# Two-layer trunk of RG-LRU, HGRN and S5 mixers with MLP

A Trainium2 kernel in Tile, and a series of changes to it. Each change is traced through the code, then its result is given.

The kernel runs two token streams, a with T = 528 and b with T = 272, through two layers of RG-LRU, HGRN and S5 mixers followed by a squared-ReLU MLP. Weights arrive by DMA and `wsplit` splits them into high and low parts, which `product` multiplies with split activations in three PSUM-accumulated matmuls per k. Temporaries come from tagged pools that `phase` opens and closes around each stage, and PSUM banks come from the tags in `banks`. S5 tables and mixer outputs that outlive a stage pass through DRAM tiles. Tile derives every semaphore from tile accesses, and a tile waits for a free slot of its tag at its first write.

## The inputs

The reference program's inputs, by name, type and shape:

~~~text
x_prompt: float32 [1, 512, 1024]
x_sample: float32 [1, 256, 1024]
meta_tokens: float32 [16, 1024]
norm_mix: float32 [2, 1024]
w_in: float32 [2, 1024, 2944]
conv_w: float32 [2, 4, 384]
conv_b: float32 [2, 384]
rg_wr: float32 [2, 2, 6, 64, 64]
rg_br: float32 [2, 2, 384]
rg_wi: float32 [2, 2, 6, 64, 64]
rg_bi: float32 [2, 2, 384]
rg_lambda: float32 [2, 2, 384]
hgrn_lb_logits: float32 [2, 2, 384]
s5_a_re: float32 [2, 2, 16, 64]
s5_a_im: float32 [2, 2, 16, 64]
s5_log_dt: float32 [2, 2, 16]
s5_b_re: float32 [2, 2, 16, 64, 16]
s5_b_im: float32 [2, 2, 16, 64, 16]
s5_c_re: float32 [2, 2, 16, 16, 64]
s5_c_im: float32 [2, 2, 16, 16, 64]
s5_d: float32 [2, 256]
s5_glu_w: float32 [2, 256, 256]
s5_glu_b: float32 [2, 256]
mix_gain: float32 [2, 1024]
w_out: float32 [2, 1024, 1024]
norm_mlp: float32 [2, 1024]
w_up: float32 [2, 1024, 4096]
w_down: float32 [2, 4096, 1024]
norm_final: float32 [1024]
~~~

## The kernel

This version passes the check below. Parts that the changes do not touch are left out, as marked.

~~~python
import math
from contextlib import ExitStack, contextmanager
import numpy as np
import concourse.bass as bass
import concourse.tile as tile
from concourse import mybir
F32 = mybir.dt.float32
F32R = mybir.dt.float32r
BF16 = mybir.dt.bfloat16
I32 = mybir.dt.int32
AF = mybir.ActivationFunctionType
ALU = mybir.AluOpType
MULT, ADD, SUB = ALU.mult, ALU.add, ALU.subtract
D = 1024
KD = 8
META = 16
L = 2
DFF = 4096
DIN = 2944
EPS = 1e-6
NTB = 66
XA, GA, XQ, XI, XFF, XFB, XG, XU = 0, 384, 768, 1152, 1536, 1920, 2304, 2688
TWO_PI = 2 * math.pi
MAGIC = 12582912.0
# ... lines 25 to 27 left out
GELU_C = 0.044715
ORDER = "hi0 hc0 ri0 rc0 gh0 hf0 hi1 hc1 ri1 rc1 gh1 hf1 hi2 hc2 ri2 rc2 gh2 hf2 si0 sc0 si1 sc1 sf fA fB fC"
def ap(t, off, dims):
    a = t[:] if not isinstance(t, bass.AP) else t
    return bass.AP(a.tensor, a.offset + off, [list(a.ap[0])] + [list(d) for d in dims])
def flat(a):
    names = " ".join("abcdefg"[: len(a.shape) - 1])
    return a.rearrange(f"p {names} -> p ({names})") if len(a.shape) > 2 else a
class Shared:
    def __init__(self, ctx, tc, ins, outs):
        self.tc, self.nc = tc, tc.nc
        self.ins, self.outs = ins, outs
        pool = lambda n, **k: ctx.enter_context(tc.tile_pool(name=n, bufs=1, **k))
        self.cp = pool("c")
        self.dp = pool("dr", space=bass.MemoryType.DRAM)
        self.pp = pool("ps", space=bass.MemoryType.PSUM)
        self.banks = dict(mm=3, hb=3, rb=2)
        self.n = 0
        self.pc = {}
class Stream:
    def __init__(self, ctx, g, name, side, x, y, nx):
        self.g, self.name, self.side = g, name, side
        self.xin, self.yout, self.nx = x, y, nx
        self.T = META + 128 * nx
        self.NC, self.NCH = 2 * nx, self.T // 8
        self.CH = [META + 64 * k for k in range(self.NC)]
        self.halves = tuple((c, min(256 + META * (c == 0), self.T - c), c) for c in range(0, self.T, 256 + META)[: nx // 2]) if nx > 2 else ((0, self.T, 0),)
        self.halves_last = tuple((META + c, 256, c) for c in range(0, self.T - META, 256))
        self.wp = ctx.enter_context(self.tc.tile_pool(name=name + "_w", bufs=1))
        self.op = ctx.enter_context(self.tc.tile_pool(name=name + "_o", bufs=1))
        self.ready = {}
    def __getattr__(self, k):
        return getattr(self.g, k)
    @contextmanager
    def phase(self, name, tags, tmp, bank):
        with ExitStack() as st:
            self.gp = {t: st.enter_context(self.tc.tile_pool(name=f"{self.name}{name}_{t}", bufs=1, side=self.side, reuse_waits="tile")) for t in tags}
            self.tags, self.tmp, self.bank = tags, tmp, bank
            yield
    def _t(self, pool, shape, dt, tag, bufs):
        self.g.n += 1
        return pool.tile(list(shape), dt, tag=tag, name=f"{tag}_{self.g.n}", bufs=bufs)
    def c(self, shape, tag, dt=F32):
        return self._t(self.cp, shape, dt, tag, 1)
    def t(self, tag, shape=None, dt=F32):
        tag = tag or self.tmp
        shape = shape or (128, self.T)
        assert math.prod(shape[1:]) <= self.tags[tag][0], (tag, shape)
        return self._t(self.gp[tag], shape, dt, tag, self.tags[tag][1])
    def s(self, shape=None, dt=F32):
        return self.t(None, shape, dt)
    @contextmanager
    def using(self, tmp, bank):
        was = self.tmp, self.bank
        self.tmp, self.bank = tmp, bank
        yield
        self.tmp, self.bank = was
    def ps(self, tag=None):
        tag = tag or self.bank
        return self._t(self.pp, (128, 512), F32, tag, self.banks[tag])
    def dram(self, shape, tag):
        return self._t(self.dp, shape, F32, tag, 1)
    def buffers(self):
        self.pbd = self.c((128, self.NC, 2, 64), self.name + "pbd")
        self.nc.gpsimd.memset(flat(self.pbd[:]), 0.0)
        self.hdr = [self.dram((128, self.T), f"{self.name}h{k}") for k in range(KD)]
        self.ydr = [self.dram((128, self.T), f"{self.name}y{k}") for k in range(KD)]
    def setup(self):
        nc, g = self.nc, self.g
        ident = g.ident = self.c((128, 128), "ident")
        nc.vector.memset(ident[:], 1.0)
        nc.gpsimd.affine_select(out=ident[:], in_=ident[:], pattern=[[-1, 128]], compare_op=ALU.is_equal, fill=0.0, base=0, channel_multiplier=1)
        g.ones = self.c((128, 1), "ones")
        nc.vector.memset(self.ones[:], 1.0)
        g.bones = self.c((128, 128), "bones")
        nc.vector.memset(self.bones[:], 0.0)
        for h in range(2):
            nc.vector.memset(self.bones[h * 64 : h * 64 + 64, h * 64 : h * 64 + 64], 1.0)
        g.zb = self.c((1, 2), "zb", BF16)
        nc.vector.memset(self.zb[:], 0.0)
        g.consts = {}
        for n, v in (("eps", EPS), ("eps4", 4 * EPS), ("eps16", 16 * EPS), ("halfpi", math.pi / 2)):
            self.consts[n] = t = self.c((128, 1), "k_" + n)
            nc.vector.memset(t[:], v)
        a, b = self.s((128, 64), I32), self.s((128, 64), I32)
        nc.gpsimd.iota(a[:], pattern=[[0, 64]], base=0, channel_multiplier=1)
        nc.gpsimd.iota(b[:], pattern=[[1, 64]], base=0, channel_multiplier=0)
        nc.vector.tensor_scalar(out=a[:], in0=a[:], scalar1=63, scalar2=None, op0=ALU.bitwise_and)
        nc.vector.tensor_tensor(out=a[:], in0=a[:], in1=b[:], op=ALU.bitwise_xor)
        g.masks = {}
        for m in (1, 2, 4, 8, 16, 32):
            mk = self.c((128, 64), f"mk{m}", I32)
            nc.vector.tensor_scalar(out=b[:], in0=a[:], scalar1=2 * m - 0.5, scalar2=None, op0=ALU.is_lt)
            nc.vector.tensor_scalar(out=mk[:], in0=a[:], scalar1=m - 0.5, scalar2=None, op0=ALU.is_gt)
            nc.vector.tensor_tensor(out=mk[:], in0=mk[:], in1=b[:], op=MULT)
            self.masks[m] = mk
        g.eye2 = self.c((32, 16), "eye2")
        nc.vector.tensor_tensor(out=self.eye2[:], in0=ident[0:32, 0:16], in1=ident[0:32, 16:32], op=ADD)
        g.sdr = [
            dict(E=self.dram((4, 2, 128, 2, 2, 128), f"E{l}"), F=self.dram((4, 2, 128, 2, 2, 128), f"F{l}"), W=self.dram((8, 32, 240), f"W{l}"), TB=self.dram((8, 128, 2, 2, NTB), f"TB{l}"), r8=self.c((128, 16), f"r8{l}"))
            for l in range(L)
        ]
    def params(self):
        nc, g, ident = self.nc, self.g, self.ident
        I = self.ins
# ... lines 133 to 140 left out
        r = self.s((16, 32))
        nc.sync.dma_start(r[:], I["s5_d"].rearrange("l (gp x) -> (l gp) x", x=32))
        ps = self.ps()
        nc.tensor.transpose(ps[0:32, 0:16], r[:], ident[0:16, 0:16])
# ... lines 145 to 149 left out
        for g2 in range(2):
            nc.sync.dma_start(ld[g2 : g2 + 1, :], I["s5_log_dt"].rearrange("l d (gp g2) -> g2 (l d gp)", g2=2)[g2 : g2 + 1])
        ps = self.ps()
        nc.tensor.matmul(ps[:, 0:32], sel[:], ld[:], start=True, stop=True)
# ... lines 154 to 192 left out
        for n in ("rg_br", "rg_bi", "s5_glu_b"):
            a = self.pc[n]
            self.half[n] = t = self.c((128, a.shape[1]), "h_" + n)
            nc.vector.tensor_scalar(out=t[:], in0=a, scalar1=0.5, scalar2=None, op0=MULT)
    def gate_weights(self, l, i):
        gw = self.t("gw", (128, 2, 2, 128))
        self.nc.gpsimd.memset(flat(gw[:]), 0.0)
        for g, n in ((0, "rg_wr"), (1, "rg_wi")):
            for par in range(2):
                r = slice(par * 64, par * 64 + 64)
                self.nc.sync.dma_start(gw[r, :, g, r], self.ins[n][l, :, 2 * i + par].rearrange("d k j -> k d j"))
        return gw
    def columns(self, n, group, q=None):
        nc = self.nc
# ... lines 207 to 209 left out
        for name, pat in group:
            a = self.ins[name]
            a = a.rearrange("l d (gp g2) p -> (l d gp) (g2 p)", g2=2) if pat is None else a.rearrange(pat, p=128)
            (q or nc.sync).dma_start(r[off : off + a.shape[0], :], a)
            where[name] = (off, a.shape[0])
            off += a.shape[0]
        ps = self.ps()
        nc.tensor.transpose(ps[:, 0:off], r[0:off, :], self.ident[0:off, 0:off])
        col = self.c((128, off), f"pc{n}")
        nc.scalar.activation(col[:], ps[:, 0:off], AF.Copy)
        for name, (o, w) in where.items():
            self.pc[name] = col[:, o : o + w]
    def load(self, first):
        nc, T = self.nc, self.T
        src = [(self.ins["meta_tokens"], META)]
        src += [(self.xin[0, i * 128 : i * 128 + 128], 128) for i in range(self.nx)]
        xs = []
        for a, n in src:
            xs.append((self.t("x", (n, D)), n))
            nc.sync.dma_start(xs[-1][0][:], a)
            if len(xs) == 3:
                self.fetch("w_in", 0, XFF)
        if first:
            first.columns(2, [("norm_mix", "l (k p) -> (l k) p")], nc.scalar)
        gain = self.pc["norm_mix"]
        h = [self.t("h") for _ in range(KD)]
        self.x = [(self._t(self.op, (128, T), F32R, f"xh{k}", 1), self._t(self.op, (128, T), F32R, f"xl{k}", 1)) for k in range(KD)]
        stat = [self.ps("hb") for _ in self.halves]
        sq = self.c((128, 8), self.name + "sq")
        for b, (c0, w, _) in enumerate(self.halves):
            sl = slice(c0, c0 + w)
            parts = ((0, 1, 2), (3, 4))[b]
            o = 0
            for i in parts:
                x, n = xs[i]
                junk = self.t("m", (n, D))
                nc.scalar.activation(junk[:], x[:], AF.Square, accum_out=sq[0:n, i : i + 1])
                nc.tensor.matmul(stat[b][:, o : o + n], ap(sq[0:n], i, [[0, 128]]), self.ident[0:n, 0:n], start=True, stop=True)
                o += n
            for k in range(KD):
                ps = self.ps("mm")
                o = 0
                for i in parts:
                    x, n = xs[i]
                    nc.tensor.transpose(ps[:, o : o + n], x[:, k * 128 : k * 128 + 128], self.ident[0:n, 0:n])
                    o += n
                gk = gain[:, k : k + 1]
                hi, lo = self.x[k]
                nc.scalar.activation(hi[:, sl], ps[:, 0:w], AF.Copy, scale=gk)
                nc.vector.scalar_tensor_tensor(out=lo[:, sl], in0=ps[:, 0:w], scalar=gk, in1=hi[:, sl].bitcast(F32), op0=MULT, op1=SUB)
                (nc.vector.tensor_copy, nc.scalar.copy)[k % 2](h[k][:, sl], ps[:, 0:w])
        if first:
            first.params()
        self.r1 = self._t(self.op, (128, T), F32, "r1", 1)
        self.rstd([(x[:, 0:w], c0, w) for x, (c0, w, _) in zip(stat, self.halves)], 1.0 / D, "eps", out=self.r1)
        for k in range(KD):
            nc.sync.dma_start(self.hdr[k][:], h[k][:])
    def final(self, m, t):
# ... lines 268 to 273 left out
        self.done.append(t)
        was, self.sq = self.sq, self.s((128, n))
        nc.scalar.activation(self.sq[:], t[:], AF.Square)
        if 0 < m < KD - 1:
            nc.gpsimd.tensor_tensor(out=self.sq[:], in0=self.sq[:], in1=was[:], op=ADD)
        def turn(i, b):
            ps = self.ps("hb")
            for k in range(4):
                nc.tensor.transpose(ps[:, k * 128 : k * 128 + 128], self.done[4 * b + k][:, i * 128 : i * 128 + 128], self.ident[:])
            return ps
        def put(i, b, o):
            (nc.sync, nc.scalar)[b].dma_start(self.yout[0, i * 128 : i * 128 + 128, b * 512 : b * 512 + 512], o[:])
# ... lines 286 to 290 left out
        if m == KD - 1:
            ps = self.ps("rb")
            for i in range(nt):
                for j, q in enumerate((was, self.sq)):
                    nc.tensor.matmul(ps[:, i : i + 1], q[:, i * 128 : i * 128 + 128], self.ones[:, 0:1], start=(j == 0), stop=(j == 1))
            st = self.t("t", (128, nt))
# ... lines 297 to 299 left out
            for i in range(nt):
# ... lines 301 to 306 left out
                put(i, 1, o)
    def split(self, k, y, gain, rs=None, n=None):
        nc, n = self.nc, n or self.T
        hi = self._t(self.op, (128, n), F32R, f"xh{k}", 1)
        lo = self._t(self.op, (128, n), F32R, f"xl{k}", 1)
        if rs is None:
            nc.scalar.activation(hi[:], y[:], AF.Copy, scale=gain)
            nc.vector.scalar_tensor_tensor(out=lo[:], in0=y[:], scalar=gain, in1=hi[:].bitcast(F32), op0=MULT, op1=SUB)
        else:
            nc.vector.scalar_tensor_tensor(out=y[:], in0=y[:], scalar=gain, in1=rs[:], op0=MULT, op1=MULT)
            nc.scalar.activation(hi[:], y[:], AF.Copy)
            nc.gpsimd.tensor_tensor(out=lo[:], in0=y[:], in1=hi[:].bitcast(F32), op=SUB)
        return hi, lo
    def sumsq(self, ys):
        nc = self.nc
        acc = None
        for y in ys:
            q = self.s()
            nc.scalar.activation(q[:], y[:], AF.Square)
            if acc is not None:
                nc.gpsimd.tensor_tensor(out=q[:], in0=q[:], in1=acc[:], op=ADD)
            acc = q
        return self.total(acc, self.halves)
    def total(self, acc, parts, w=None):
        out = []
        for c0, n, _ in parts:
            ps = self.ps()
            self.nc.tensor.matmul(ps[:, 0:n], ap(self.ones, 0, [[0, 128]]) if w is None else w[:], acc[:, c0 : c0 + n], start=True, stop=True)
            out.append((ps[:, 0:n], c0, n))
        return out
    def rstd(self, pss, scale, eps, out=None):
        r = out or self.s()
        for ps, c0, n in pss:
            self.nc.scalar.activation(r[:, c0 : c0 + n], ps, AF.Ln, scale=scale, bias=self.consts[eps][:])
        self.nc.scalar.activation(r[:], r[:], AF.Exp, scale=-0.5)
        return r
    def wsplit(self, raw):
        hi = self._t(self.wp, raw.shape, F32R, "wh", 2)
        lo = self._t(self.wp, raw.shape, F32R, "wl", 2)
        self.nc.scalar.activation(hi[:], raw, AF.Copy)
        self.nc.gpsimd.tensor_tensor(out=lo[:], in0=raw, in1=hi[:].bitcast(F32), op=SUB)
        return hi, lo
    def raw(self, shape):
        return self._t(self.wp, shape, F32, "wr", 3)
    def product(self, w, xs, halves, evac):
        nc = self.nc
        for b, (c0, n, o) in enumerate(halves):
            ps = self.ps("mm")
            last = len(xs) - 1
            for k, (xh, xl) in enumerate(xs):
                wh, wl = w[k]
                nc.tensor.matmul(ps[:, 0:n], wh, xh[:, c0 : c0 + n], start=(k == 0), stop=False)
                nc.tensor.matmul(ps[:, 0:n], wh, xl[:, c0 : c0 + n], start=False, stop=False)
                nc.tensor.matmul(ps[:, 0:n], wl, xh[:, c0 : c0 + n], start=False, stop=(k == last))
            evac(b, ps[:, 0:n])
    def fetch(self, name, l, c):
        key = name, l, c
        if key not in self.ready:
            raw = self.raw((128, KD, 128))
            self.nc.sync.dma_start(raw[:], self.ins[name][l].rearrange("(k p) f -> p k f", p=128)[:, :, c : c + 128])
            hi, lo = self.wsplit(raw[:])
            self.ready[key] = [(hi[:, k], lo[:, k]) for k in range(KD)]
        return self.ready[key]
    def project(self, l, cols, evacs):
        for c, ev in zip(cols, evacs):
            self.product(self.fetch("w_in", l, c), self.x, self.halves, ev)
    def scaled(self, out):
        def ev(b, ps):
            c0, n, _ = self.halves[b]
            sl = slice(c0, c0 + n)
            self.nc.vector.tensor_tensor(out=out[:, sl], in0=ps, in1=self.r1[:, sl], op=MULT)
        return ev
    def gelu(self, x):
        nc = self.nc
        u = self.s()
        nc.scalar.activation(u[:], x[:], AF.Square)
        nc.vector.scalar_tensor_tensor(out=u[:], in0=u[:], scalar=1.0 / GELU_C, in1=x[:], op0=ADD, op1=MULT)
        nc.scalar.activation(u[:], u[:], AF.Tanh, scale=math.sqrt(2.0 / math.pi) * GELU_C)
        nc.vector.scalar_tensor_tensor(out=x[:], in0=u[:], scalar=1.0, in1=x[:], op0=ADD, op1=MULT)
    def rglru_in(self, l, i):
        nc, T = self.nc, self.T
        xp = self.s((128, T + 3))
        for c0, n in ((0, 2), (T + 2, 1)):
            nc.gpsimd.memset(xp[:, c0 : c0 + n], 0.0)
        gw = self.gate_weights(l, i)
        def ev(b, ps):
            c0, n, _ = self.halves[b]
            nc.vector.tensor_tensor(out=xp[:, c0 + 2 : c0 + 2 + n], in0=ps, in1=self.r1[:, c0 : c0 + n], op=MULT)
        g = self.s()
        self.project(l, (XA + 128 * i, GA + 128 * i), (ev, self.scaled(g)))
        return xp, g, gw
    def rglru(self, l, i, xp, g, gw):
        nc, W = self.nc, self.T
        cw = lambda j: self.pc["conv_w"][:, (l * 4 + j) * 3 + i : (l * 4 + j) * 3 + i + 1]
        xc = self.s()
        nc.scalar.activation(xc[:], xp[:, 0:W], AF.Identity, scale=cw(0), bias=self.pc["conv_b"][:, l * 3 + i : l * 3 + i + 1])
# ... lines 403 to 405 left out
        for d in range(2):
            c = (l * 2 + d) * 3 + i
            col = lambda t: t[:, c : c + 1]
            t = [self.s((128, W)) for _ in range(2)]
            for gi, b in ((0, "rg_br"), (1, "rg_bi")):
                for c0, n, _ in self.halves:
                    ps = self.ps()
                    nc.tensor.matmul(ps[:, 0:n], gw[:, d, gi], xc[:, c0 : c0 + n], start=True, stop=True)
                    nc.scalar.activation(t[gi][:, c0 : c0 + n], ps[:, 0:n], AF.Tanh, scale=0.5, bias=col(self.half[b]))
            a, q = self.s((128, W)), self.s((128, W))
# ... lines 416 to 422 left out
        self.gelu(g)
        hs = []
        for d in range(2):
            (a, q), t = aq[d], ts[d]
            with self.tc.issue_after(before.ins):
                nc.scalar.activation(q[:], q[:], AF.Sqrt)
            nc.vector.tensor_tensor(out=q[:], in0=q[:], in1=t[1][:], op=MULT)
# ... lines 430 to 432 left out
            else:
                rev = lambda x: ap(x, W - 1, [[-1, W]])
                nc.vector.tensor_tensor_scan(out=rev(hh), data0=rev(a), data1=rev(q), initial=0.0, op0=MULT, op1=ADD)
            hs.append(hh)
        nc.gpsimd.tensor_tensor(out=hs[0][:], in0=hs[0][:], in1=hs[1][:], op=ADD)
        nc.vector.tensor_tensor(out=g[:], in0=g[:], in1=hs[0][:], op=MULT)
        return g
    def hgrn_in(self, l, i):
        nc, T = self.nc, self.T
        FP, K2, Q, V = self.t("hd", (128, 2, T)), self.t("hd", (128, 2, T)), self.s(), self.s()
        self.project(l, (XFF + 128 * i, XFB + 128 * i), [self.scaled(K2[:, d]) for d in range(2)])
        for d in range(2):
# ... lines 445 to 454 left out
    def to_tokens(self, src, dst, dstm):
        nc, w = self.nc, 128 * self.nx
        ps = self.ps()
        for k in range(self.nx):
            nc.tensor.transpose(ps[:, k * 128 : k * 128 + 128], src[:, META + 128 * k : META + 128 * k + 128], self.ident[:])
        pm, o = (ps, w) if w < 512 else (None, 0)
        if dstm is not None:
            pm = pm or self.ps()
            nc.tensor.transpose(pm[0:META, o : o + 128], src[:, 0:META], self.ident[:])
        nc.scalar.activation(flat(dst[:]), ps[:, 0:w], AF.Copy)
        if dstm is not None:
            nc.scalar.activation(dstm[:], pm[0:META, o : o + 128], AF.Copy)
# ... lines 467 to 484 left out
    def hgrn(self, l, FP, K2, Q, V):
# ... lines 486 to 488 left out
        K = self.s()
# ... lines 490 to 492 left out
        QF = self.t("hd", (128, 2, T))
# ... lines 494 to 511 left out
        SB = self.t("hd", (128, 2, n, 64))
# ... lines 513 to 539 left out
        O = self.s()
# ... lines 541 to 568 left out
    def hgrn_gate(self, l, i):
        nc = self.nc
        g, t = self.s(), self.s()
        self.project(l, [XG + 128 * i], [self.scaled(g)])
        nc.scalar.activation(t[:], g[:], AF.Tanh, scale=0.5)
        nc.vector.scalar_tensor_tensor(out=g[:], in0=t[:], scalar=1.0, in1=g[:], op0=ADD, op1=MULT)
        return g
    def s5_setup(self, l):
# ... lines 577 to 581 left out
        BRI = self.s((128, 2, 16, 16))
# ... lines 583 to 586 left out
        def sm(w):
            if pools[1] + w > 576:
                pools[:] = [self.s((128, 576)), 0]
            pools[1] += w
            return pools[0][:, pools[1] - w : pools[1]]
        def cmul(o, a, b, t, tt=tt):
            tt(out=t[0], in0=a[1], in1=b[1], op=MULT)
            tt(out=t[1], in0=a[0], in1=b[1], op=MULT)
            tt(out=o[1], in0=a[1], in1=b[0], op=MULT)
            tt(out=o[0], in0=a[0], in1=b[0], op=MULT)
            tt(out=o[0], in0=o[0], in1=t[0], op=SUB)
            tt(out=o[1], in0=o[1], in1=t[1], op=ADD)
# ... lines 599 to 614 left out
        PW = self.s((128, 2, 16, 9))
# ... lines 616 to 673 left out
        CL = self.s((128, 4, 2, 64))
# ... lines 675 to 680 left out
        BD = [self.s((128, 2, 8, 32)) for _ in range(2)]
# ... lines 682 to 687 left out
        CT = self.s((128, 4, 128))
# ... lines 689 to 692 left out
        for qd in range(4):
            pt = self.ps()
            for d in range(2):
                g0 = 8 * d + 2 * qd
                pwr = lambda ri, n0, st, n: ap(PW, ri * 144 + g0 * 9 + n0, [[9, 2], [st, n], [0, 16]])
                EN, tE = self.s((128, 2, 2, 8, 16)), self.s((128, 2, 2, 8, 16))
                p = [pwr(i, 7 * d, 1 - 2 * d, 8) for i in range(2)]
# ... lines 700 to 709 left out
                ET = self.s((128, 2, 2, 128))
# ... lines 711 to 726 left out
    def s5_in(self, l, ft):
        x = self.s()
        self.project(l, [XU + 128 * ft], [self.scaled(x)])
        return x
    def s5(self, l, ft, XUt):
        nc, dr, N = self.nc, self.sdr[l], self.NCH
        tt = nc.vector.tensor_tensor
        ng = min(4, self.tags[self.tmp][0] // 128)
        X = [self.s((N, ng, 8, 16)) for _ in range(8 // ng)]
        for b in range(2):
# ... lines 737 to 741 left out
        ZT = [self.s((N, ng, 8, 16)) for _ in range(8 // ng)]
        for gq in range(4):
            gp = ft * 4 + gq
            UT, TB = self.s((128, 256)), self.s((128, 2, 2, NTB))
            TT = UT[:].rearrange("p (g f) -> p g f", g=2)
            U = self.t("su", (128, 2, N))
            if ng == 4:
                E, F = (self.s((128, 2, 2, 128)) for _ in range(2))
                e, f = ([x[:, d] for d in range(2)] for x in (E, F))
                nc.sync.dma_start(flat(E[:]).rearrange("p (d x) -> p d x", d=2), dr["E"][gp // 2, :, :, gp % 2].rearrange("d p r f -> p d (r f)"))
            else:
                e, f = ([self.s((128, 2, 128)) for _ in range(2)] for _ in range(2))
                for d in range(2):
                    nc.sync.dma_start(flat(e[d][:]), dr["E"][gp // 2, d, :, gp % 2].rearrange("p r f -> p (r f)"))
            ps = self.ps()
            for g2 in range(2):
                g = gq * 2 + g2
                nc.tensor.transpose(ps[:, g2 * N : g2 * N + N], flat(X[g // ng][:, g % ng]), self.ident[0:N, 0:N])
            nc.scalar.activation(flat(U[:]), ps[:, 0 : 2 * N], AF.Copy)
            nc.sync.dma_start(flat(TB[:]), flat(dr["TB"][gp]))
            if ng == 4:
                nc.sync.dma_start(flat(F[:]).rearrange("p (d x) -> p d x", d=2), dr["F"][gp // 2, :, :, gp % 2].rearrange("d p r f -> p d (r f)"))
            else:
                for d in range(2):
                    nc.sync.dma_start(flat(f[d][:]), dr["F"][gp // 2, d, :, gp % 2].rearrange("p r f -> p (r f)"))
            w = dr["W"][gp]
            for g2 in range(2):
                nc.sync.dma_start(TT[:, g2], bass.AP(w.tensor, w.offset + g2 * 16 * 240, [[16, 8], [240, 16], [1, 128]]))
            AB = [self.s((128, 2, 2, N)) for _ in range(2)]
            ps = self.ps()
            for d in range(2):
                for ri in range(2):
                    for g2 in range(2):
                        nc.tensor.matmul(ps[g2 * 64 : g2 * 64 + 64, (d * 2 + ri) * N : (d * 2 + ri) * N + N], e[d][:, ri, g2 * 64 : g2 * 64 + 64], U[:, g2], start=True, stop=True)
            o = lambda t, o, s1: ap(t, o, [[2 * N, 2], [s1, 2], [1, N]])
            tb = lambda i: ap(TB, i * 2 * NTB, [[NTB, 2], [0, 2], [1, N]])
            tt(out=o(AB[0], 0, N), in0=o(ps, 0, N), in1=tb(0), op=MULT)
            tt(out=o(AB[1], 0, N), in0=o(ps, N, -N), in1=tb(1), op=MULT)
            v = lambda t, o: ap(t, o, [[2 * N, 2], [1, N]])
            nc.gpsimd.tensor_tensor(out=v(AB[0], 0), in0=v(AB[0], 0), in1=v(AB[1], 0), op=ADD)
            nc.gpsimd.tensor_tensor(out=v(AB[0], N), in0=v(AB[0], N), in1=v(AB[1], N), op=SUB)
            GH = [self.s((128, 2, 2, N)) for _ in range(2)]
            for d in range(2):
                for ri in range(2):
                    x = (d * 2 + ri) * N
                    sc = lambda t: ap(t, x, [[1, N]]) if d == 0 else ap(t, x + N - 1, [[-1, N]])
                    nc.vector.tensor_tensor_scan(out=sc(GH[0]), data0=ap(dr["r8"], 8 * d + gp, [[0, N]]), data1=sc(AB[0]), initial=0.0, op0=MULT, op1=ADD)
            tt(out=o(AB[0], 0, N), in0=o(GH[0], 0, N), in1=tb(0), op=MULT)
            tt(out=o(AB[1], 0, N), in0=o(GH[0], N, -N), in1=tb(1), op=MULT)
            for d in range(2):
                for ri, op in ((0, SUB), (1, ADD)):
                    x = (d * 2 + ri) * N
                    sh = lambda t: ap(t, x + d, [[1, N - 1]])
                    nc.gpsimd.tensor_tensor(out=ap(GH[1], x + 1 - d, [[1, N - 1]]), in0=sh(AB[0]), in1=sh(AB[1]), op=op)
                nc.gpsimd.memset(ap(GH[1], d * 2 * N + (0, N - 1)[d], [[N, 2]]), 0.0)
            for g2 in range(2):
                ps = self.ps()
# ... lines 799 to 801 left out
                for d in range(2):
                    for ri in range(2):
                        nc.tensor.matmul(out, GH[1][r, d, ri], f[d][r, ri], start=False, stop=(d == 1 and ri == 1))
                for b, zt in enumerate(ZT):
                    nc.scalar.activation(zt[:, :, gq * 2 + g2], ps[0:N, b * ng * 16 : b * ng * 16 + ng * 16].rearrange("p (j h) -> p j h", j=ng), AF.Copy)
# ... lines 807 to 815 left out
    def s5_glu(self, l, Z):
        nc = self.nc
        gw = [self.s((128, 256)) for _ in range(2)]
        for k in range(2):
            nc.sync.dma_start(gw[k][:], self.ins["s5_glu_w"][l, k * 128 : k * 128 + 128])
        ys = []
        for m in range(2):
            t = self.s()
            for c0, n, _ in self.halves:
                ps = self.ps()
                for k in range(2):
                    nc.tensor.matmul(ps[:, 0:n], gw[k][:, m * 128 : m * 128 + 128], Z[k][:, c0 : c0 + n], start=(k == 0), stop=(k == 1))
                nc.scalar.activation(t[:, c0 : c0 + n], ps[:, 0:n], AF.Tanh, scale=0.25, bias=self.half["s5_glu_b"][:, l * 2 + m : l * 2 + m + 1])
            ys.append(t)
        for t, z in zip(ys, Z):
            nc.vector.scalar_tensor_tensor(out=t[:], in0=t[:], scalar=1.0, in1=z[:], op0=ADD, op1=MULT)
        return ys
    def norm_in(self, l, h):
        gain = self.pc["norm_mix"]
        self.x = [self.split(k, h[k], gain[:, l * KD + k : l * KD + k + 1]) for k in range(KD)]
        self.fetch("w_in", l, XFF)
        pss = self.sumsq(h)
        self.r1 = self._t(self.op, (128, self.T), F32, "r1", 1)
        self.rstd(pss, 1.0 / D, "eps", out=self.r1)
        for k in range(KD):
            self.nc.sync.dma_start(self.hdr[k][:], h[k][:])
    def mix(self, l):
        nc = self.nc
        got = {}
        def finish(k0, nk):
            ys = []
            for k in range(k0, k0 + nk):
                ys.append(self.s())
                nc.sync.dma_start(ys[-1][:], self.ydr[k][:])
            r = self.rstd(self.sumsq(ys), 1.0 / (128 * nk), "eps4" if k0 == 3 else "eps16")
            for k, y in enumerate(ys, k0):
                self.x[k] = self.split(k, y, self.pc["mix_gain"][:, l * KD + k : l * KD + k + 1], r)
        keep = lambda k, y: nc.sync.dma_start(self.ydr[k][:], y[:])
        def step(op, i):
            if op == "hi":
                got["h", i] = self.hgrn_in(l, i)
            elif op == "hc":
                got["o", i] = self.hgrn(l, *got["h", i])
            elif op == "gh":
                got["g", i] = self.hgrn_gate(l, i)
            elif op == "hf":
                o = got["o", i]
                nc.vector.tensor_tensor(out=o[:], in0=o[:], in1=got["g", i][:], op=MULT)
                keep(3 + i, o)
            elif op == "ri":
                got["r", i] = self.rglru_in(l, i)
            elif op == "rc":
                keep(i, self.rglru(l, i, *got["r", i]))
            elif op == "si":
                got["s", i] = self.s5_in(l, i)
            elif op == "sc":
                got["z", i] = self.s5(l, i, got["s", i])
            elif op == "sf":
                for j, y in enumerate(self.s5_glu(l, [got["z", 0], got["z", 1]])):
                    keep(6 + j, y)
        for w in ORDER.split():
            tag = "hs" if w[0] == "h" or w in ("gh0", "gh1", "gh2", "fB") else "ss" if w[0] == "s" and "ss" in self.tags else "rs"
            with self.using(tag, "hb" if tag == "hs" else "rb"):
                if w[0] == "f":
                    finish(*dict(fA=(0, 3), fB=(3, 3), fC=(6, 2))[w])
                else:
                    step(w[:2], int(w[2:] or 0))
    def mix_out(self, l):
        nc = self.nc
        n, halves = (self.T, self.halves) if l < L - 1 else (128 * self.nx, self.halves_last)
        new = []
        src = self.ins["w_out"][l].rearrange("(k p) f -> p k f", p=128)
        for m in range(KD):
            raw = self.raw((128, KD, 128))
            nc.sync.dma_start(raw[:], src[:, :, m * 128 : m * 128 + 128])
            hi, lo = self.wsplit(raw[:])
            t, res = self.t("h", (128, n)), self.s((128, n))
            nc.sync.dma_start(res[:], self.hdr[m][:, self.T - n : self.T])
            def ev(b, ps, t=t, res=res):
                c0, w, o = halves[b]
                nc.vector.tensor_tensor(out=t[:, o : o + w], in0=ps, in1=res[:, o : o + w], op=ADD)
            self.product([(hi[:, k], lo[:, k]) for k in range(KD)], self.x, halves, ev)
            new.append(t)
        return new
    def mlp(self, l, h):
        nc = self.nc
        n = h[0].shape[1]
        halves = self.halves if n == self.T else tuple((o, w, o) for _, w, o in self.halves_last)
        self.x = [self.split(k, h[k], self.pc["norm_mlp"][:, l * KD + k : l * KD + k + 1], n=n) for k in range(KD)]
        self.fetch("w_up", l, 0)
        down = self.ins["w_down"][l]
        NB = 8
# ... lines 908 to 914 left out
                    def ev(bb, ps, t=t):
                        sl = slice(halves[bb][0], halves[bb][0] + halves[bb][1])
                        nc.scalar.activation(t[:, sl], ps, AF.Relu)
                        nc.vector.tensor_tensor(out=t[:, sl], in0=t[:, sl], in1=ps, op=MULT)
# ... lines 919 to 924 left out
        def downs(b, us):
            for mq in range(2):
                for mp in range(2):
                    raw = self.raw((128, 4, 256))
                    c0 = mq * 512 + mp * 256
                    nc.sync.dma_start(raw[:], down[b * 512 : b * 512 + 512, c0 : c0 + 256].rearrange("(k p) f -> p k f", p=128))
                    hi, lo = self.wsplit(raw[:])
                    for mi in range(2):
                        m = mq * 4 + mp * 2 + mi
                        ms_ = slice(mi * 128, mi * 128 + 128)
                        def ev(bb, ps, t=h[m]):
                            sl = slice(halves[bb][0], halves[bb][0] + halves[bb][1])
                            nc.vector.tensor_tensor(out=t[:, sl], in0=ps, in1=t[:, sl], op=ADD)
                        self.product([(hi[:, k, ms_], lo[:, k, ms_]) for k in range(4)], us, halves, ev)
                        if b == NB - 1:
                            nc.vector.tensor_tensor(out=h[m][:], in0=h[m][:], in1=r2[:], op=MULT)
                            if l == L - 1:
                                self.final(m, h[m])
# ... lines 943 to 949 left out
        pss = self.total(acc, halves)
        ms, r2 = self.s((128, n)), self._t(self.op, (128, n), F32, "r1", 1)
        for ps, c0, w in pss:
            nc.vector.tensor_scalar(out=ms[:, c0 : c0 + w], in0=ps, scalar1=1.0 / D, scalar2=EPS, op0=MULT, op1=ADD)
        for t in h:
            nc.vector.tensor_tensor(out=t[:], in0=t[:], in1=ms[:], op=MULT)
        nc.vector.reciprocal(r2[:], ms[:])
        for b in range(NB):
            nxt = ups(b + 1) if b + 1 < NB else None
            downs(b, us)
            us = nxt
        return h
    def mixers(self, l, **k):
        U = self.T + 3
        with self.phase(f"m{l}", {t: (dict(gw=512, hm=128, hn=32, su=2 * self.NCH, hd=2 * self.T).get(t, U), n) for t, n in k.items()}, "rs", "rb"):
            self.mix(l)
    def feed(self, l, **k):
        with self.phase(f"f{l}", {t: (dict(u=2 * self.T, t=512).get(t, self.T), n) for t, n in k.items()}, "m", "rb"):
            h = self.mlp(l, self.mix_out(l))
            if l + 1 < L:
                self.norm_in(l + 1, h)
MIX_A = dict(gw=2, hm=3, hn=4, su=2, hd=5, hs=9, rs=13)
MIX_B = dict(gw=2, hm=3, hn=4, su=2, hd=5, hs=9, rs=12, ss=18)
def trunk_kernel(tc, ins, outs):
    with ExitStack() as ctx:
        g = Shared(ctx, tc, ins, outs)
        a = Stream(ctx, g, "a", "left", ins["x_prompt"], outs[0], 4)
        b = Stream(ctx, g, "b", "right", ins["x_sample"], outs[1], 2)
        with a.phase("s0", dict(p=(10752, 1), t=(576, 11)), "t", "rb"):
            a.setup()
            a.buffers()
            b.buffers()
            with b.phase("i", dict(x=(D, 3), m=(D, 2), h=(b.T, 8)), "m", "rb"):
                b.load(a)
            a.s5_setup(0)
        b.mixers(0, **MIX_B)
        with a.phase("i", dict(x=(D, 5), m=(D, 1), h=(a.T, 8)), "m", "rb"):
            a.load(None)
        a.mixers(0, **MIX_A)
        b.feed(0, h=8, m=3, u=6)
        with a.phase("s1", dict(p=(10752, 1), t=(576, 11)), "t", "rb"):
            a.s5_setup(1)
        b.mixers(1, **MIX_B)
        a.feed(0, h=8, m=3, u=6)
        a.mixers(1, **MIX_A)
        b.feed(1, h=8, m=3, u=6, t=6)
        a.feed(1, h=8, m=3, u=6, t=9)
_INS = [
    "x_prompt", "x_sample", "meta_tokens", "norm_mix", "w_in", "conv_w", "conv_b", "rg_wr", "rg_br", "rg_wi", "rg_bi", "rg_lambda",
    "hgrn_lb_logits", "s5_a_re", "s5_a_im", "s5_log_dt", "s5_b_re", "s5_b_im", "s5_c_re", "s5_c_im", "s5_d", "s5_glu_w", "s5_glu_b",
    "mix_gain", "w_out", "norm_mlp", "w_up", "w_down", "norm_final",
]
_OUTS = [((1, 512, 1024), "float32"), ((1, 256, 1024), "float32")]
def kernel(**inputs):
    import concourse.bacc as _bacc
    import concourse.tile as _tile
    from concourse import mybir as _mybir
    from concourse.bass_utils import run_bass_kernel_spmd as _run
    nc = _bacc.Bacc("TRN2", target_bir_lowering=False, num_devices=1)
    arrays, ins, outs = {}, {}, []
    for name in _INS:
        a = np.ascontiguousarray(inputs[name])
        arrays[f"in_{name}_dram"] = a
        ins[name] = nc.dram_tensor(f"in_{name}_dram", a.shape, _mybir.dt.from_np(a.dtype), kind="ExternalInput").ap()
    for i, (shape, dtype) in enumerate(_OUTS):
        outs.append(nc.dram_tensor(f"out_{i}_dram", shape, _mybir.dt.from_np(np.dtype(dtype)), kind="ExternalOutput").ap())
    with _tile.TileContext(nc, schedule_with_timeline_sim=True) as tc:
        trunk_kernel(tc, ins, outs)
    r = _run(nc, [arrays], core_ids=[0])
    return tuple(r.results[0][f"out_{i}_dram"] for i in range(len(_OUTS)))
~~~

## The check

Each version is built for the chip and then run in the instruction-level simulator with its race detector on. The run must end, and the outputs must be finite and agree with the reference within bounds. A version can fail by a data race (a PSUM bank conflict among them), a semaphore race, a deadlock, NaN or inf, wrong values, a read of memory that it has not written, or a refusal by the build. The simulator fills memory that was never written with NaN and refuses most reads of bytes that still belong to an earlier tile. Tile gives a tile its slot at its first write; tiles of one tag take their slots in the order in which the code first writes them, while other ready work may be reordered; a deadlock over slots is found when the kernel is built.

## Change 1, to the kernel above

~~~diff
--- before.py
+++ after.py
@@ -39,6 +39,7 @@
         self.ins, self.outs = ins, outs
         pool = lambda n, **k: ctx.enter_context(tc.tile_pool(name=n, bufs=1, **k))
         self.cp = pool("c")
+        self.wp = pool("w")
         self.dp = pool("dr", space=bass.MemoryType.DRAM)
         self.pp = pool("ps", space=bass.MemoryType.PSUM)
         self.banks = dict(mm=3, hb=3, rb=2)
@@ -53,7 +54,6 @@
         self.CH = [META + 64 * k for k in range(self.NC)]
         self.halves = tuple((c, min(256 + META * (c == 0), self.T - c), c) for c in range(0, self.T, 256 + META)[: nx // 2]) if nx > 2 else ((0, self.T, 0),)
         self.halves_last = tuple((META + c, 256, c) for c in range(0, self.T - META, 256))
-        self.wp = ctx.enter_context(self.tc.tile_pool(name=name + "_w", bufs=1))
         self.op = ctx.enter_context(self.tc.tile_pool(name=name + "_o", bufs=1))
         self.ready = {}
     def __getattr__(self, k):
@@ -341,13 +341,13 @@
         self.nc.scalar.activation(r[:], r[:], AF.Exp, scale=-0.5)
         return r
     def wsplit(self, raw):
-        hi = self._t(self.wp, raw.shape, F32R, "wh", 2)
-        lo = self._t(self.wp, raw.shape, F32R, "wl", 2)
+        hi = self._t(self.wp, raw.shape, F32R, "wh", 3)
+        lo = self._t(self.wp, raw.shape, F32R, "wl", 3)
         self.nc.scalar.activation(hi[:], raw, AF.Copy)
         self.nc.gpsimd.tensor_tensor(out=lo[:], in0=raw, in1=hi[:].bitcast(F32), op=SUB)
         return hi, lo
     def raw(self, shape):
-        return self._t(self.wp, shape, F32, "wr", 3)
+        return self._t(self.wp, shape, F32, "wr", 4)
     def product(self, w, xs, halves, evac):
         nc = self.nc
         for b, (c0, n, o) in enumerate(halves):
@@ -767,7 +767,8 @@
             w = dr["W"][gp]
             for g2 in range(2):
                 nc.sync.dma_start(TT[:, g2], bass.AP(w.tensor, w.offset + g2 * 16 * 240, [[16, 8], [240, 16], [1, 128]]))
-            AB = [self.s((128, 2, 2, N)) for _ in range(2)]
+            AB = self.s((128, 2, 2, 2, N))
+            AB = AB[:, 0], AB[:, 1]
             ps = self.ps()
             for d in range(2):
                 for ri in range(2):
@@ -780,7 +781,8 @@
             v = lambda t, o: ap(t, o, [[2 * N, 2], [1, N]])
             nc.gpsimd.tensor_tensor(out=v(AB[0], 0), in0=v(AB[0], 0), in1=v(AB[1], 0), op=ADD)
             nc.gpsimd.tensor_tensor(out=v(AB[0], N), in0=v(AB[0], N), in1=v(AB[1], N), op=SUB)
-            GH = [self.s((128, 2, 2, N)) for _ in range(2)]
+            GH = self.s((128, 2, 2, 2, N))
+            GH = GH[:, 0], GH[:, 1]
             for d in range(2):
                 for ri in range(2):
                     x = (d * 2 + ri) * N
@@ -969,7 +971,7 @@
             if l + 1 < L:
                 self.norm_in(l + 1, h)
 MIX_A = dict(gw=2, hm=3, hn=4, su=2, hd=5, hs=9, rs=13)
-MIX_B = dict(gw=2, hm=3, hn=4, su=2, hd=5, hs=9, rs=12, ss=18)
+MIX_B = dict(gw=2, hm=3, hn=4, su=2, hd=5, hs=9, rs=15)
 def trunk_kernel(tc, ins, outs):
     with ExitStack() as ctx:
         g = Shared(ctx, tc, ins, outs)
~~~

The change moves the weight pool to `Shared` with deeper `wr`, `wh` and `wl` rings, packs each `AB` and `GH` pair into one tile, and drops `ss` from `MIX_B` for `rs=15`. Two things are to be checked: whether stream b's `s5` never needs more than fifteen `rs` slots at once, and whether both streams' weight tiles, prefetches included, can share one `wp` without a circular wait.

Stream b's `rs` tag is 275 columns wide, so `ng` is 2 and `s5` makes four `X` and four `ZT`. The packed `AB` and `GH` need 8 × 34 = 272 columns each, inside the `assert` in `t`. `X[g // ng]` is read only at gq = g // 2. The fullest point is `sc1` at gq = 1 before its transposes finish: the kept `z`, three `X`, four `ZT`, `UT`, `TB`, two `e` and two `f`, fourteen. When `AB` and `GH` are written, `X[1]` and both `e` are spent, so the count is 1 + 2 + 4 + 2 + 2 + 1 + 1 = 13. Fifteen slots cover both.

`self.wp` now resolves through `__getattr__` to `Shared`, while `ready` stays per stream. Slots of `wr`, `wh` and `wl` go out in code order. A prefetch of `XFF` in `load` or `norm_in` is consumed by the first product of that stream's next `hi0`; only the rest of that call and, for stream b, S5 setup stand between. The printed lines split no weight of the other stream in that gap, nor inside one `mlp` call, where `w_up` is prefetched, so no weight of the other stream waits behind a held prefetch, and no circle forms.

Verdict: it passes the check.

Result: the version passed the check.

## Change 2, on top of change 1

~~~diff
--- before.py
+++ after.py
@@ -767,8 +767,7 @@
             w = dr["W"][gp]
             for g2 in range(2):
                 nc.sync.dma_start(TT[:, g2], bass.AP(w.tensor, w.offset + g2 * 16 * 240, [[16, 8], [240, 16], [1, 128]]))
-            AB = self.s((128, 2, 2, 2, N))
-            AB = AB[:, 0], AB[:, 1]
+            AB = [self.s((128, 2, 2, N)) for _ in range(2)]
             ps = self.ps()
             for d in range(2):
                 for ri in range(2):
@@ -781,8 +780,7 @@
             v = lambda t, o: ap(t, o, [[2 * N, 2], [1, N]])
             nc.gpsimd.tensor_tensor(out=v(AB[0], 0), in0=v(AB[0], 0), in1=v(AB[1], 0), op=ADD)
             nc.gpsimd.tensor_tensor(out=v(AB[0], N), in0=v(AB[0], N), in1=v(AB[1], N), op=SUB)
-            GH = self.s((128, 2, 2, 2, N))
-            GH = GH[:, 0], GH[:, 1]
+            GH = [self.s((128, 2, 2, N)) for _ in range(2)]
             for d in range(2):
                 for ri in range(2):
                     x = (d * 2 + ri) * N
@@ -971,7 +969,7 @@
             if l + 1 < L:
                 self.norm_in(l + 1, h)
 MIX_A = dict(gw=2, hm=3, hn=4, su=2, hd=5, hs=9, rs=13)
-MIX_B = dict(gw=2, hm=3, hn=4, su=2, hd=5, hs=9, rs=15)
+MIX_B = dict(gw=2, hm=3, hn=4, su=2, hd=5, hs=9, rs=12, ss=12)
 def trunk_kernel(tc, ins, outs):
     with ExitStack() as ctx:
         g = Shared(ctx, tc, ins, outs)
~~~

The change splits `AB` and `GH` back into two tiles each and gives stream b's S5 steps their own `ss` tag of twelve slots beside `rs=12`. Two things are to be checked: whether twelve `ss` slots hold every tile live together in `s5` when `ng` is 2, and whether stream b's remaining `rs` steps, `rglru` and `finish` among them, fit twelve slots.

With T = 272, `ng` is 2. Take `sc1` at gq = 1. All four `ZT` were written at gq = 0 and are written again through gq = 3; `X[2]` and `X[3]` await their transposes; the `z` of `sc0` awaits `sf`. With `UT`, `TB`, two `f` and `AB[0]` that is 4 + 2 + 1 + 2 + 2 + 1 = 12. `tt(out=o(AB[1], 0, N), in0=o(ps, N, -N), in1=tb(1), op=MULT)` needs a thirteenth `ss` slot.

`TB` is read by that very line, and `f` by matmuls that need `GH[1]`, hence `AB[1]`. Of two `rb` banks, one is the `ps` this line must read; the next in order belongs to the g2 = 0 group, which ends on `GH[1]`. The g2 = 1 group, for which `TT[:, 1]` was loaded, gets no bank, so `UT` stays. The transposes of `X[2]` come later still. Every release waits for `AB[1]`: the circle is closed.

The printed `rs` tiles of `rglru_in`, `rglru` and `gelu` number twelve (`xp`, `g`, `xc`, eight of `t`, `a`, `q`, and `u`), and `finish` holds at most six; the kernel above passes with the same `rs=12`, so `rs` does not decide.

Verdict: it deadlocks.

Result: the version deadlocked.

~~~text
DeadlockException: Deadlock detected!
Tile m_1340_7153 (needed by I-7154, InstDMACopy from kernel.py::893) is waiting for a slot of tag 'm' of pool 'bf0_m' (bufs=3); all of that tag's slots are held by m_1322_7048, m_1328_7083, m_1334_7118.
Tile gw_1096_5988 (needed by I-5989, InstMemset from kernel.py::199) is waiting for a slot of tag 'gw' of pool 'am0_gw' (bufs=2); all of that tag's slots are held by gw_864_4288, gw_980_5138.
Tile ss_647_3167 (needed by I-3178, InstTensorTensor from kernel.py::779) is waiting for a slot of tag 'ss' of pool 'bm0_ss' (bufs=12); all of that tag's slots are held by ss_604_3004, ss_615_3057, ss_616_3058, ss_619_3077, ss_620_3078, ss_621_3079, ss_622_3080, ss_638_3148, ss_639_3149, ss_643_3153, ss_644_3154, ss_646_3166.
[cut]
~~~

## Change 3, on top of change 1

~~~diff
--- before.py
+++ after.py
@@ -767,8 +767,7 @@
             w = dr["W"][gp]
             for g2 in range(2):
                 nc.sync.dma_start(TT[:, g2], bass.AP(w.tensor, w.offset + g2 * 16 * 240, [[16, 8], [240, 16], [1, 128]]))
-            AB = self.s((128, 2, 2, 2, N))
-            AB = AB[:, 0], AB[:, 1]
+            AB = [self.s((128, 2, 2, N)) for _ in range(2)]
             ps = self.ps()
             for d in range(2):
                 for ri in range(2):
@@ -971,7 +970,7 @@
             if l + 1 < L:
                 self.norm_in(l + 1, h)
 MIX_A = dict(gw=2, hm=3, hn=4, su=2, hd=5, hs=9, rs=13)
-MIX_B = dict(gw=2, hm=3, hn=4, su=2, hd=5, hs=9, rs=15)
+MIX_B = dict(gw=2, hm=3, hn=4, su=2, hd=5, hs=9, rs=12, ss=18)
 def trunk_kernel(tc, ins, outs):
     with ExitStack() as ctx:
         g = Shared(ctx, tc, ins, outs)
~~~

The change splits `AB` into two tiles, keeps `GH` packed, and gives stream b's S5 steps an `ss` tag of eighteen slots while `rs` drops to twelve. Two things are to be checked: whether eighteen `ss` slots cover the peak of live tiles in `s5` when `ng` is 2, and whether the added `ss` pool fits SBUF beside the shared `wp` and stream a's open pools.

With `ng` = 2 `s5` asks for four `X`, four `ZT`, and per gq `UT`, `TB`, two `e`, two `f`, two `AB` and one packed `GH` of 8 × 34 = 272 columns. The kept `z` of `sc0` adds one during `sc1`. The sum is 4 + 4 + 2 + 2 + 2 + 2 + 1 + 1 = 18, so eighteen slots hold them all without a single release inside the pass. Tiles of the previous gq come earlier in code order and finish without anything of this one.

`with a.phase("s0"` ends before `b.mixers(0, **MIX_B)`, and the `s1` phase ends before `b.mixers(1, **MIX_B)`, so none of stream a's phase pools is open then. Open are `c`, `w` and the two `_o` pools. `w` takes (4 + 3 + 3) × 4 KiB = 40 KiB; the `_o` pools take 17 × (2112 + 1088) bytes, 53.1 KiB. `MIX_B` at 1120 padded bytes per `rs`, `ss` and `hs` slot comes to at most 59.9 KiB. That is 153 KiB of the 208 KiB the Trainium skill's SBUF page calls usable, which leaves 55 KiB for the constants in `c`; the kernel above held the same `MIX_B` beside 56 KiB of weight pools.

Verdict: it passes the check.

Result: the version passed the check.

## Change 4, to the kernel above

This one passes the check and is taken as given; a later change starts from it.

~~~diff
--- before.py
+++ after.py
@@ -41,7 +41,7 @@
         self.cp = pool("c")
         self.dp = pool("dr", space=bass.MemoryType.DRAM)
         self.pp = pool("ps", space=bass.MemoryType.PSUM)
-        self.banks = dict(mm=3, hb=3, rb=2)
+        self.banks = dict(amm=2, bmm=2, hb=2, rb=2)
         self.n = 0
         self.pc = {}
 class Stream:
@@ -84,6 +84,8 @@
         self.tmp, self.bank = was
     def ps(self, tag=None):
         tag = tag or self.bank
+        if tag == "mm":
+            tag = self.name + tag
         return self._t(self.pp, (128, 512), F32, tag, self.banks[tag])
     def dram(self, shape, tag):
         return self._t(self.dp, shape, F32, tag, 1)
@@ -968,14 +970,14 @@
             h = self.mlp(l, self.mix_out(l))
             if l + 1 < L:
                 self.norm_in(l + 1, h)
-MIX_A = dict(gw=2, hm=3, hn=4, su=2, hd=5, hs=9, rs=13)
-MIX_B = dict(gw=2, hm=3, hn=4, su=2, hd=5, hs=9, rs=12, ss=18)
+MIX_A = dict(gw=2, hm=3, hn=4, su=2, hd=5, hs=8, rs=13)
+MIX_B = dict(gw=2, hm=3, hn=4, su=2, hd=5, hs=9, rs=15)
 def trunk_kernel(tc, ins, outs):
     with ExitStack() as ctx:
         g = Shared(ctx, tc, ins, outs)
         a = Stream(ctx, g, "a", "left", ins["x_prompt"], outs[0], 4)
         b = Stream(ctx, g, "b", "right", ins["x_sample"], outs[1], 2)
-        with a.phase("s0", dict(p=(10752, 1), t=(576, 11)), "t", "rb"):
+        with a.phase("s0", dict(t=(576, 11)), "t", "rb"):
             a.setup()
             a.buffers()
             b.buffers()
~~~

## Change 5, on top of change 4

This one passes the check and is taken as given; a later change starts from it.

~~~diff
--- before.py
+++ after.py
@@ -61,9 +61,11 @@
     @contextmanager
     def phase(self, name, tags, tmp, bank):
         with ExitStack() as st:
+            was = [getattr(self, k, None) for k in ("gp", "tags", "tmp", "bank")]
             self.gp = {t: st.enter_context(self.tc.tile_pool(name=f"{self.name}{name}_{t}", bufs=1, side=self.side, reuse_waits="tile")) for t in tags}
             self.tags, self.tmp, self.bank = tags, tmp, bank
             yield
+            self.gp, self.tags, self.tmp, self.bank = was
     def _t(self, pool, shape, dt, tag, bufs):
         self.g.n += 1
         return pool.tile(list(shape), dt, tag=tag, name=f"{tag}_{self.g.n}", bufs=bufs)
@@ -84,8 +86,6 @@
         self.tmp, self.bank = was
     def ps(self, tag=None):
         tag = tag or self.bank
-        if tag == "mm":
-            tag = self.name + tag
         return self._t(self.pp, (128, 512), F32, tag, self.banks[tag])
     def dram(self, shape, tag):
         return self._t(self.dp, shape, F32, tag, 1)
@@ -249,7 +249,7 @@
                 nc.tensor.matmul(stat[b][:, o : o + n], ap(sq[0:n], i, [[0, 128]]), self.ident[0:n, 0:n], start=True, stop=True)
                 o += n
             for k in range(KD):
-                ps = self.ps("mm")
+                ps = self.ps(self.name + "mm")
                 o = 0
                 for i in parts:
                     x, n = xs[i]
@@ -349,11 +349,11 @@
         self.nc.gpsimd.tensor_tensor(out=lo[:], in0=raw, in1=hi[:].bitcast(F32), op=SUB)
         return hi, lo
     def raw(self, shape):
-        return self._t(self.wp, shape, F32, "wr", 3)
+        return self._t(self.wp, shape, F32, "wr", 2)
     def product(self, w, xs, halves, evac):
         nc = self.nc
         for b, (c0, n, o) in enumerate(halves):
-            ps = self.ps("mm")
+            ps = self.ps(self.name + "mm")
             last = len(xs) - 1
             for k, (xh, xl) in enumerate(xs):
                 wh, wl = w[k]
@@ -841,7 +841,7 @@
         self.rstd(pss, 1.0 / D, "eps", out=self.r1)
         for k in range(KD):
             self.nc.sync.dma_start(self.hdr[k][:], h[k][:])
-    def mix(self, l):
+    def mix(self, l, tables=None):
         nc = self.nc
         got = {}
         def finish(k0, nk):
@@ -876,6 +876,8 @@
                 for j, y in enumerate(self.s5_glu(l, [got["z", 0], got["z", 1]])):
                     keep(6 + j, y)
         for w in ORDER.split():
+            if w == "si0" and tables:
+                tables()
             tag = "hs" if w[0] == "h" or w in ("gh0", "gh1", "gh2", "fB") else "ss" if w[0] == "s" and "ss" in self.tags else "rs"
             with self.using(tag, "hb" if tag == "hs" else "rb"):
                 if w[0] == "f":
@@ -961,10 +963,10 @@
             downs(b, us)
             us = nxt
         return h
-    def mixers(self, l, **k):
+    def mixers(self, l, tables=None, **k):
         U = self.T + 3
         with self.phase(f"m{l}", {t: (dict(gw=512, hm=128, hn=32, su=2 * self.NCH, hd=2 * self.T).get(t, U), n) for t, n in k.items()}, "rs", "rb"):
-            self.mix(l)
+            self.mix(l, tables)
     def feed(self, l, **k):
         with self.phase(f"f{l}", {t: (dict(u=2 * self.T, t=512).get(t, self.T), n) for t, n in k.items()}, "m", "rb"):
             h = self.mlp(l, self.mix_out(l))
@@ -983,19 +985,18 @@
             b.buffers()
             with b.phase("i", dict(x=(D, 3), m=(D, 2), h=(b.T, 8)), "m", "rb"):
                 b.load(a)
-            a.s5_setup(0)
-        b.mixers(0, **MIX_B)
-        with a.phase("i", dict(x=(D, 5), m=(D, 1), h=(a.T, 8)), "m", "rb"):
-            a.load(None)
+            with a.phase("i", dict(x=(D, 5), m=(D, 1), h=(a.T, 8)), "m", "rb"):
+                a.load(None)
+            b.mixers(0, lambda: a.s5_setup(0), **MIX_B)
         a.mixers(0, **MIX_A)
-        b.feed(0, h=8, m=3, u=6)
-        with a.phase("s1", dict(p=(10752, 1), t=(576, 11)), "t", "rb"):
-            a.s5_setup(1)
+        b.feed(0, h=8, m=2, u=6)
+        with b.phase("s1", dict(t=(576, 11)), "t", "rb"):
+            b.s5_setup(1)
         b.mixers(1, **MIX_B)
         a.feed(0, h=8, m=3, u=6)
         a.mixers(1, **MIX_A)
-        b.feed(1, h=8, m=3, u=6, t=6)
-        a.feed(1, h=8, m=3, u=6, t=9)
+        b.feed(1, h=8, m=2, u=6, t=6)
+        a.feed(1, h=8, m=3, u=8, t=9)
 _INS = [
     "x_prompt", "x_sample", "meta_tokens", "norm_mix", "w_in", "conv_w", "conv_b", "rg_wr", "rg_br", "rg_wi", "rg_bi", "rg_lambda",
     "hgrn_lb_logits", "s5_a_re", "s5_a_im", "s5_log_dt", "s5_b_re", "s5_b_im", "s5_c_re", "s5_c_im", "s5_d", "s5_glu_w", "s5_glu_b",
~~~

## Change 6, on top of change 5

~~~diff
--- before.py
+++ after.py
@@ -86,6 +86,8 @@
         self.tmp, self.bank = was
     def ps(self, tag=None):
         tag = tag or self.bank
+        if tag == "mm":
+            tag = self.name + tag
         return self._t(self.pp, (128, 512), F32, tag, self.banks[tag])
     def dram(self, shape, tag):
         return self._t(self.dp, shape, F32, tag, 1)
@@ -249,7 +251,7 @@
                 nc.tensor.matmul(stat[b][:, o : o + n], ap(sq[0:n], i, [[0, 128]]), self.ident[0:n, 0:n], start=True, stop=True)
                 o += n
             for k in range(KD):
-                ps = self.ps(self.name + "mm")
+                ps = self.ps("mm")
                 o = 0
                 for i in parts:
                     x, n = xs[i]
@@ -353,7 +355,7 @@
     def product(self, w, xs, halves, evac):
         nc = self.nc
         for b, (c0, n, o) in enumerate(halves):
-            ps = self.ps(self.name + "mm")
+            ps = self.ps("mm")
             last = len(xs) - 1
             for k, (xh, xl) in enumerate(xs):
                 wh, wl = w[k]
@@ -769,7 +771,8 @@
             w = dr["W"][gp]
             for g2 in range(2):
                 nc.sync.dma_start(TT[:, g2], bass.AP(w.tensor, w.offset + g2 * 16 * 240, [[16, 8], [240, 16], [1, 128]]))
-            AB = [self.s((128, 2, 2, N)) for _ in range(2)]
+            AB = self.s((128, 2, 2, 2, N))
+            AB = AB[:, 0], AB[:, 1]
             ps = self.ps()
             for d in range(2):
                 for ri in range(2):
@@ -782,7 +785,8 @@
             v = lambda t, o: ap(t, o, [[2 * N, 2], [1, N]])
             nc.gpsimd.tensor_tensor(out=v(AB[0], 0), in0=v(AB[0], 0), in1=v(AB[1], 0), op=ADD)
             nc.gpsimd.tensor_tensor(out=v(AB[0], N), in0=v(AB[0], N), in1=v(AB[1], N), op=SUB)
-            GH = [self.s((128, 2, 2, N)) for _ in range(2)]
+            GH = self.s((128, 2, 2, 2, N))
+            GH = GH[:, 0], GH[:, 1]
             for d in range(2):
                 for ri in range(2):
                     x = (d * 2 + ri) * N
@@ -968,24 +972,24 @@
         with self.phase(f"m{l}", {t: (dict(gw=512, hm=128, hn=32, su=2 * self.NCH, hd=2 * self.T).get(t, U), n) for t, n in k.items()}, "rs", "rb"):
             self.mix(l, tables)
     def feed(self, l, **k):
-        with self.phase(f"f{l}", {t: (dict(u=2 * self.T, t=512).get(t, self.T), n) for t, n in k.items()}, "m", "rb"):
+        with self.phase(f"f{l}", {t: (dict(u=2 * self.T, t=512).get(t, self.T), n) for t, n in k.items()}, "m", "mm"):
             h = self.mlp(l, self.mix_out(l))
             if l + 1 < L:
                 self.norm_in(l + 1, h)
-MIX_A = dict(gw=2, hm=3, hn=4, su=2, hd=5, hs=8, rs=13)
-MIX_B = dict(gw=2, hm=3, hn=4, su=2, hd=5, hs=9, rs=15)
+MIX_A = dict(gw=2, hm=3, hn=4, su=2, hd=5, hs=9, rs=13)
+MIX_B = dict(gw=2, hm=3, hn=4, su=2, hd=5, hs=9, rs=12, ss=18)
 def trunk_kernel(tc, ins, outs):
     with ExitStack() as ctx:
         g = Shared(ctx, tc, ins, outs)
         a = Stream(ctx, g, "a", "left", ins["x_prompt"], outs[0], 4)
         b = Stream(ctx, g, "b", "right", ins["x_sample"], outs[1], 2)
-        with a.phase("s0", dict(t=(576, 11)), "t", "rb"):
+        with a.phase("s0", dict(p=(10752, 1), t=(576, 11)), "t", "rb"):
             a.setup()
             a.buffers()
             b.buffers()
-            with b.phase("i", dict(x=(D, 3), m=(D, 2), h=(b.T, 8)), "m", "rb"):
+            with b.phase("i", dict(x=(D, 3), m=(D, 2), h=(b.T, 8)), "m", "mm"):
                 b.load(a)
-            with a.phase("i", dict(x=(D, 5), m=(D, 1), h=(a.T, 8)), "m", "rb"):
+            with a.phase("i", dict(x=(D, 5), m=(D, 1), h=(a.T, 8)), "m", "mm"):
                 a.load(None)
             b.mixers(0, lambda: a.s5_setup(0), **MIX_B)
         a.mixers(0, **MIX_A)
~~~

The change maps `mm` to per-stream banks inside `ps`, makes it the default bank for load and feed, packs `AB` and `GH`, and restores `p`, `hs=9` and `ss=18`. Two things are to be checked: whether stream b's enlarged mixer pools fit SBUF while phase `s0` is open, and whether two `mm` banks per stream serve both `product` and `total` without a circular wait.

The version it starts from opens `s0` without `p`, and `t` looks up `self.tags[tag]`, so no tile of tag `p` exists. A pool's slots are sized by its tiles, hence `p` takes nothing. During `b.mixers(0, ...)` the open pools are `t` with 11 × 2304 bytes, 24.8 KiB; `MIX_B`, at most 59.9 KiB; two weight pools of six 4 KiB tiles, 48 KiB; and the `_o` pools, 53.1 KiB. That is 186 KiB of the 208 KiB on the Trainium skill's SBUF page. Pool `c` has 22 KiB; its printed tiles, of which `pbd` at 4 KiB and 2 KiB are the largest, come to about 9 KiB before the `pc` columns, each at most 512 bytes because `ident` is 128 wide.

The tags `amm`, `bmm`, `hb` and `rb` take 2 + 2 + 2 + 2 = 8 banks. `product` holds one bank until its `evac` reads it. `total` holds two for stream a, one per half, and one for stream b. In `mlp` the `tensor_scalar` loop reads them before the next product; in `norm_in` the `Ln` of `rstd` does. The printed evacuations of earlier products in `feed` read `ps`, `t` or `res`, not `ms` or `r2`, so they free their banks without waiting for `total`.

Verdict: it passes the check.

Result: the version passed the check.

## Change 7, on top of change 1

~~~diff
--- before.py
+++ after.py
@@ -341,8 +341,8 @@
         self.nc.scalar.activation(r[:], r[:], AF.Exp, scale=-0.5)
         return r
     def wsplit(self, raw):
-        hi = self._t(self.wp, raw.shape, F32R, "wh", 3)
-        lo = self._t(self.wp, raw.shape, F32R, "wl", 3)
+        hi = self._t(self.wp, raw.shape, F32R, "wh", 2)
+        lo = self._t(self.wp, raw.shape, F32R, "wl", 2)
         self.nc.scalar.activation(hi[:], raw, AF.Copy)
         self.nc.gpsimd.tensor_tensor(out=lo[:], in0=raw, in1=hi[:].bitcast(F32), op=SUB)
         return hi, lo
~~~

The change lowers the `wh` and `wl` rings of the shared weight pool from three slots to two, leaving `wr` at four. Two things are to be checked: whether a split weight prefetched by `fetch` and kept in `ready` can hold its slot until use without blocking an earlier-needed `wsplit`, and whether each stream's `product` finishes with its `wh` and `wl` tiles before their slots are rewritten.

`fetch` stores a split pair in `ready`, but the dictionary does not keep the slot: Tile releases a tile after its last accessor. The `w_up` prefetch of `mlp` shares its call with no weight of the other stream, so it stands as in the kernel above, whose rings also have two slots. A prefetch of `XFF` stands inside `norm_in` or `load`. `ORDER` begins with `hi0`, whose `project` asks for `XFF + 128 * i` with i = 0, the same key. `a.load(None)` is followed by `a.mixers(0, **MIX_A)`, `a.feed(0, ...)` by `a.mixers(1, **MIX_A)`, and stream b's `load` and `feed(0, ...)` by its own mixers with only S5 setup between. The prefetched pair is therefore the next one multiplied; it takes one of two slots and no earlier-needed `wsplit` stands behind it.

`wh` is written by ScalarE, read by GpSimd as `hi[:].bitcast(F32)`, and read by two matmuls per k; `wl` is read by the third. A later `wsplit` into the same slot waits for all of these. The Trainium skill's TensorE page has matmuls complete in program order, so the final one covers the rest. In `downs` the pair serves both `mi` products and is released after the second. Reuse is ordered for either stream.

Verdict: it passes the check.

Result: the version passed the check.
